# Staged weight preparation and reordered Winograd products in the gate/up phase of both FFNs

A Trainium2 kernel in Tile, reviewed for correctness before it was run.

## The reference

~~~python
import jax, jax.numpy as jnp
from jax import lax
import numpy as np
D_MODEL = 1024
BATCH = 1
SEQ = 1024
DEPTH = 1
N_META = 16
EPS = 1e-6
D_FF = 2816
CHUNK = 64
A_DK = 128
A_DV = 128
A_HEADS = D_MODEL // A_DV
A_CONV = 4
A_WK = A_HEADS * A_DK
A_WV = A_HEADS * A_DV
B_N = 64
B_HEADS = D_MODEL // B_N
B_W = B_HEADS * B_N
W_LORA = 64
AA_LORA = 64
G_LORA = 160
B_GN_EPS = B_N * 1e-5
B_COLS = 3 * B_W + W_LORA + AA_LORA + G_LORA
IN_SIZES = (A_WK, A_WK, A_WV, A_WV, A_HEADS, A_HEADS, B_COLS, D_MODEL, D_MODEL)
IN_TOTAL = sum(IN_SIZES)
kernel_name = "meta_macaron_deltanet_rwkv7_hybrid"
def _offsets(sizes):
    out, acc = [], 0
    for s in sizes[:-1]:
        acc += s
        out.append(acc)
    return out
def _rmsnorm(x, gain):
    xf = x.astype(jnp.float32)
    y = xf * lax.rsqrt(jnp.mean(xf * xf, axis=-1, keepdims=True) + EPS)
    return (y * gain.astype(jnp.float32)).astype(x.dtype)
def _l2norm(x):
    xf = x.astype(jnp.float32)
    return xf * lax.rsqrt(jnp.sum(xf * xf, axis=-1, keepdims=True) + 1e-6)
def _swiglu(x, w_gu, w_down):
    gate, up = jnp.split(x @ w_gu, 2, axis=-1)
    return (jax.nn.silu(gate) * up) @ w_down
def _causal_dwconv(x, w):
    k = w.shape[0]
    return lax.conv_general_dilated(x, w[:, None, :].astype(x.dtype), window_strides=(1,),
                                    padding=[(k - 1, 0)], dimension_numbers=('NWC', 'WIO', 'NWC'),
                                    feature_group_count=x.shape[-1])
def _gated_delta_chunked(q, k, v, beta, g):
    b, h, t, dk = q.shape
    dv = v.shape[-1]
    n = t // CHUNK
    def ch(z):
        return z.reshape((b, h, n, CHUNK) + z.shape[3:])
    q, k, v, beta, g = ch(q), ch(k), ch(v), ch(beta), ch(g)
    g = jnp.cumsum(g, axis=-1)
    kb = k * beta[..., None]
    vb = v * beta[..., None]
    idx = jnp.arange(CHUNK)
    incl = idx[:, None] >= idx[None, :]
    strict = idx[:, None] > idx[None, :]
    diff = g[..., :, None] - g[..., None, :]
    decay = jnp.where(incl, jnp.exp(jnp.where(incl, diff, 0.0)), 0.0)
    m = jnp.where(strict, jnp.einsum('bhncd,bhnsd->bhncs', kb, k) * decay, 0.0)
    eye = jnp.eye(CHUNK, dtype=m.dtype)
    tinv = lax.linalg.triangular_solve(m + eye, jnp.broadcast_to(eye, m.shape), left_side=True,
                                       lower=True, unit_diagonal=True)
    u = jnp.einsum('bhncs,bhnsd->bhncd', tinv, vb)
    wk = jnp.einsum('bhncs,bhnsd->bhncd', tinv, kb * jnp.exp(g)[..., None])
    attn = jnp.einsum('bhncd,bhnsd->bhncs', q, k) * decay
    qg = q * jnp.exp(g)[..., None]
    g_last = g[..., -1]
    k_tail = k * jnp.exp(g_last[..., None] - g)[..., None]
    def step(state, inp):
        u_i, w_i, attn_i, qg_i, kt_i, gl_i = inp
        v_new = u_i - jnp.einsum('bhcd,bhde->bhce', w_i, state)
        o = jnp.einsum('bhcd,bhde->bhce', qg_i, state) + jnp.einsum('bhcs,bhse->bhce', attn_i, v_new)
        state = state * jnp.exp(gl_i)[..., None, None] + jnp.einsum('bhcd,bhce->bhde', kt_i, v_new)
        return state, o
    xs = (jnp.moveaxis(u, 2, 0), jnp.moveaxis(wk, 2, 0), jnp.moveaxis(attn, 2, 0),
          jnp.moveaxis(qg, 2, 0), jnp.moveaxis(k_tail, 2, 0), jnp.moveaxis(g_last, 2, 0))
    s0 = jnp.zeros((b, h, dk, dv), jnp.float32)
    _, o = lax.scan(step, s0, xs)
    return jnp.moveaxis(o, 0, 2).reshape(b, h, t, dv)
def _deltanet_branch(q, k, v, z, beta_pre, alpha_pre, conv_w, log_rate, dt_bias, out_gain):
    bsz, t, _ = q.shape
    qkv = jax.nn.silu(_causal_dwconv(jnp.concatenate([q, k, v], axis=-1), conv_w))
    q, k, v = jnp.split(qkv, [A_WK, 2 * A_WK], axis=-1)
    q = _l2norm(q.reshape(bsz, t, A_HEADS, A_DK)) * (A_DK ** -0.5)
    k = _l2norm(k.reshape(bsz, t, A_HEADS, A_DK))
    v = v.reshape(bsz, t, A_HEADS, A_DV).astype(jnp.float32)
    beta = jax.nn.sigmoid(beta_pre.astype(jnp.float32))
    g = -jnp.exp(log_rate.astype(jnp.float32)) * jax.nn.softplus(
        alpha_pre.astype(jnp.float32) + dt_bias.astype(jnp.float32))
    pad = CHUNK - N_META
    def prep(a):
        a = jnp.pad(a, ((0, 0), (pad, 0)) + ((0, 0),) * (a.ndim - 2))
        return jnp.moveaxis(a, 2, 1)
    o = _gated_delta_chunked(prep(q), prep(k), prep(v), prep(beta), prep(g))
    o = jnp.moveaxis(o, 1, 2)[:, pad:]
    o = o * lax.rsqrt(jnp.mean(o * o, axis=-1, keepdims=True) + EPS) * out_gain.astype(jnp.float32)
    o = o.reshape(bsz, t, A_WV) * jax.nn.silu(z.astype(jnp.float32))
    return o.astype(z.dtype)
def _rwkv7_scan(r, w, k, v, a_vec, b_vec):
    def step(state, inp):
        r_t, w_t, k_t, v_t, a_t, b_t = inp
        sa = jnp.einsum('bhvk,bhk->bhv', state, a_t)
        state = state * w_t[:, :, None, :] + sa[..., None] * b_t[:, :, None, :] \
            + v_t[..., None] * k_t[:, :, None, :]
        return state, jnp.einsum('bhvk,bhk->bhv', state, r_t)
    bsz, t, h, n = r.shape
    xs = tuple(jnp.moveaxis(a, 1, 0) for a in (r, w, k, v, a_vec, b_vec))
    s0 = jnp.zeros((bsz, h, n, n), jnp.float32)
    _, y = lax.scan(step, s0, xs)
    return jnp.moveaxis(y, 0, 1)
def _rwkv7_branch(zb, mu, w0, w_up, a0, a_up, g_up, k_k, k_a, r_k, ln_gain, ln_bias):
    bsz, t, _ = zb.shape
    f32 = jnp.float32
    zf = zb.astype(f32)
    prev = jnp.pad(zf, ((0, 0), (1, 0), (0, 0)))[:, :-1]
    zf = zf + (prev - zf) * mu.astype(f32)
    r, k, v, wd, ad, gd = jnp.split(
        zf, [B_W, 2 * B_W, 3 * B_W, 3 * B_W + W_LORA, 3 * B_W + W_LORA + AA_LORA], axis=-1)
    w_log = -jax.nn.softplus(-(w0.astype(f32) + jnp.tanh(wd) @ w_up.astype(f32))) - 0.5
    decay = jnp.exp(-jnp.exp(w_log))
    a = jax.nn.sigmoid(a0.astype(f32) + ad @ a_up.astype(f32))
    gate = jax.nn.sigmoid(gd) @ g_up.astype(f32)
    hs = (bsz, t, B_HEADS, B_N)
    kk = _l2norm((k * k_k.astype(f32)).reshape(hs))
    k = k * (1.0 + (a - 1.0) * k_a.astype(f32))
    r, k, v, decay, a = r.reshape(hs), k.reshape(hs), v.reshape(hs), decay.reshape(hs), a.reshape(hs)
    y = _rwkv7_scan(r, decay, k, v, -kk, kk * a)
    mean = jnp.mean(y, axis=-1, keepdims=True)
    var = jnp.mean(jnp.square(y - mean), axis=-1, keepdims=True)
    y = (y - mean) * lax.rsqrt(var + B_GN_EPS) * ln_gain.astype(f32).reshape(B_HEADS, B_N) \
        + ln_bias.astype(f32).reshape(B_HEADS, B_N)
    y = y + jnp.sum(r * k * r_k.astype(f32), axis=-1, keepdims=True) * v
    return (y.reshape(bsz, t, B_W) * gate).astype(zb.dtype)
def setup_inputs(seed: int = 0) -> dict:
    key = jax.random.key(seed)
    ks = jax.random.split(key, 32)
    f32 = jnp.float32
    def nrm(k, shape, scale):
        return jax.random.normal(k, shape, f32) * scale
    def gain(k, shape):
        return 1.0 + 0.02 * jax.random.normal(k, shape, f32)
    dt = jnp.exp(jax.random.uniform(ks[8], (DEPTH, A_HEADS), f32, np.log(1e-3), np.log(1e-1)))
    return {
        "x": nrm(ks[0], (BATCH, SEQ, D_MODEL), 1.0),
        "meta_tokens": nrm(ks[1], (N_META, D_MODEL), 1.0),
        "ffn1_norm": gain(ks[2], (DEPTH, D_MODEL)),
        "ffn1_w_gu": nrm(ks[3], (DEPTH, D_MODEL, 2 * D_FF), D_MODEL ** -0.5),
        "ffn1_w_down": nrm(ks[4], (DEPTH, D_FF, D_MODEL), D_FF ** -0.5),
        "mix_norm": gain(ks[5], (DEPTH, D_MODEL)),
        "w_in": nrm(ks[6], (DEPTH, D_MODEL, IN_TOTAL), D_MODEL ** -0.5),
        "a_conv_w": nrm(ks[7], (DEPTH, A_CONV, 2 * A_WK + A_WV), A_CONV ** -0.5),
        "a_log_rate": jnp.log(jax.random.uniform(ks[9], (DEPTH, A_HEADS), f32, 1.0, 16.0)),
        "a_dt_bias": dt + jnp.log(-jnp.expm1(-dt)),
        "a_out_norm": gain(ks[10], (DEPTH, A_DV)),
        "b_shift_mu": jax.random.uniform(ks[11], (DEPTH, B_COLS), f32, 0.0, 1.0),
        "b_w0": jax.random.uniform(ks[12], (DEPTH, B_W), f32, -6.5, -1.5),
        "b_w_up": nrm(ks[13], (DEPTH, W_LORA, B_W), 0.5 * W_LORA ** -0.5),
        "b_a0": nrm(ks[14], (DEPTH, B_W), 0.1),
        "b_a_up": nrm(ks[15], (DEPTH, AA_LORA, B_W), AA_LORA ** -0.5),
        "b_g_up": nrm(ks[16], (DEPTH, G_LORA, B_W), G_LORA ** -0.5),
        "b_k_k": 0.85 + 0.05 * jax.random.normal(ks[17], (DEPTH, B_W), f32),
        "b_k_a": 1.0 + 0.05 * jax.random.normal(ks[18], (DEPTH, B_W), f32),
        "b_r_k": nrm(ks[19], (DEPTH, B_HEADS, B_N), 0.1),
        "b_ln_gain": gain(ks[20], (DEPTH, B_W)),
        "b_ln_bias": nrm(ks[21], (DEPTH, B_W), 0.02),
        "w_out": nrm(ks[22], (DEPTH, D_MODEL, D_MODEL), D_MODEL ** -0.5),
        "ffn2_norm": gain(ks[23], (DEPTH, D_MODEL)),
        "ffn2_w_gu": nrm(ks[24], (DEPTH, D_MODEL, 2 * D_FF), D_MODEL ** -0.5),
        "ffn2_w_down": nrm(ks[25], (DEPTH, D_FF, D_MODEL), D_FF ** -0.5),
        "final_norm": gain(ks[26], (D_MODEL,)),
    }
def reference(x, meta_tokens, ffn1_norm, ffn1_w_gu, ffn1_w_down, mix_norm, w_in, a_conv_w,
              a_log_rate, a_dt_bias, a_out_norm, b_shift_mu, b_w0, b_w_up, b_a0, b_a_up, b_g_up,
              b_k_k, b_k_a, b_r_k, b_ln_gain, b_ln_bias, w_out, ffn2_norm, ffn2_w_gu, ffn2_w_down,
              final_norm):
    bsz = x.shape[0]
    meta = jnp.broadcast_to(meta_tokens[None].astype(x.dtype), (bsz, N_META, D_MODEL))
    h = jnp.concatenate([meta, x], axis=1)
    for l in range(DEPTH):
        h = h + 0.5 * _swiglu(_rmsnorm(h, ffn1_norm[l]), ffn1_w_gu[l], ffn1_w_down[l])
        u = _rmsnorm(h, mix_norm[l])
        aq, ak, av, az, abeta, aalpha, bcols, ga, gb = jnp.split(u @ w_in[l], _offsets(IN_SIZES), axis=-1)
        o_a = _deltanet_branch(aq, ak, av, az, abeta, aalpha, a_conv_w[l], a_log_rate[l],
                               a_dt_bias[l], a_out_norm[l])
        o_b = _rwkv7_branch(bcols, b_shift_mu[l], b_w0[l], b_w_up[l], b_a0[l], b_a_up[l], b_g_up[l],
                            b_k_k[l], b_k_a[l], b_r_k[l], b_ln_gain[l], b_ln_bias[l])
        merged = jax.nn.sigmoid(ga) * o_a + jax.nn.sigmoid(gb) * o_b
        h = h + merged @ w_out[l]
        h = h + 0.5 * _swiglu(_rmsnorm(h, ffn2_norm[l]), ffn2_w_gu[l], ffn2_w_down[l])
    return _rmsnorm(h, final_norm)[:, N_META:]
_drawn_inputs = setup_inputs
def setup_inputs(seed=0):
    import zlib
    import numpy as np
    out = dict(_drawn_inputs(seed))
    spreads = {}
    factors = {'ffn1_norm': 5.68,
     'mix_norm': 3.77,
     'a_out_norm': 30.28,
     'b_w_up': 8.0,
     'b_a0': 6.094,
     'b_k_k': 151.496,
     'b_k_a': 4.226,
     'b_ln_gain': 200.0,
     'b_ln_bias': 200.0,
     'ffn2_norm': 23.717,
     'final_norm': 22.074}
    for name, (base, spread) in spreads.items():
        noise = np.random.default_rng([zlib.crc32(name.encode()), seed]).standard_normal(out[name].shape)
        drawn = base * np.exp(spread * noise) if base else spread * noise
        out[name] = __import__('jax').numpy.asarray(drawn.astype(out[name].dtype))
    for name, factor in factors.items():
        out[name] = (out[name] * factor).astype(out[name].dtype)
    return out
~~~

## The kernel before

This version deadlocked:

~~~text
DeadlockException: Deadlock detected!
Tile wrx_25582 (needed by I-25583, InstDMACopy from kernel.py::286) is waiting for a slot of tag 'wrx' (without tag= or offset=, a tile's tag is its name) of pool 'wx' (bufs=1); all of that tag's slots are held by wrx_25455.
Tile w_25470 (needed by I-25471, InstActivation from kernel.py::125) is waiting for a slot of tag 'w' (without tag= or offset=, a tile's tag is its name) of pool 'wp' (bufs=2); all of that tag's slots are held by w_25414, w_25457.
Tile wraw_25838 (needed by I-25839, InstDMACopy from kernel.py::284) is waiting for a slot of tag 'wraw' (without tag= or offset=, a tile's tag is its name) of pool 'wp' (bufs=2); all of that tag's slots are held by wraw_25580, wraw_25707.
If the tiles on a line above must be live at the same time, raise bufs= for their tag or give some of them another tag.
  line 1188, in kernel: with _tile.TileContext(nc) as tc:
~~~

Parts that the change does not touch are left out, as marked.

~~~python
import math
from contextlib import ExitStack
import numpy as np
import concourse.bass as bass
import concourse.tile as tile
from concourse import mybir
F32 = mybir.dt.float32
F32R = mybir.dt.float32r
AF = mybir.ActivationFunctionType
ALU = mybir.AluOpType
P = 128
D = 1024
KD = D // P
NMETA = 16
SEQ = 1024
T = NMETA + SEQ
DFF = 2816
NF = DFF // P
GROUPS = [6, 6, 5, 5]
SEGS = [(0, 528, 16), (528, 512, 0)]
FULL = 512
CB = 64
NCB = FULL // CB
CA = 128
NCA = FULL // CA
NPAIR = NCB // 2
NBLK = 4 * (2 * NPAIR + NCA)
CDEC = math.exp(-0.5)
EPS = 1e-6
NJ = 8
WB = 2
AHEAD = 1
S1 = 3
HK = KD // 2
HF = NF // 2
NTMP = 8
PK = {}
# ... lines 38 to 43 left out
NPK = _c
CK = {}
# ... lines 46 to 50 left out
NCK = _c
NSB = CK["rsA"][0]
def shape_constants():
# ... lines 54 to 59 left out
    put("ident", np.eye(P))
    blk = (r[:, None] // 64 == r[None, :] // 64).astype(np.float32)
    put("bd", blk)
    put("cmat", np.eye(P) - blk / 64.0)
    i = r[:, None] % 64
    t = np.arange(64)[None, :]
    put("mB", np.concatenate([(i < t), (i <= t)], 1).astype(np.float32))
    put("mA", np.where(r[:, None] <= r[None, :], 0.0, -1e30))
    im = np.arange(64)[:, None] % 32
    put("mBm", (im < np.arange(16)[None, :]).astype(np.float32))
    rs = np.ones(528)
    rs[0] = 0
    rs[16::64] = 0
    put("rsB", np.tile(rs, (P, 1)))
# ... lines 74 to 76 left out
    put("rsA", np.tile(rs, (P, 1)))
# ... lines 78 to 85 left out
def build(tc, nc, a):
    ctx = ExitStack()
    with ctx:
# ... lines 89 to 91 left out
        const = ctx.enter_context(tc.tile_pool(name="const", bufs=1))
        wp = ctx.enter_context(tc.tile_pool(name="wp", bufs=2))
        dram = ctx.enter_context(tc.tile_pool(name="dram", bufs=1, space=bass.MemoryType.DRAM))
# ... lines 95 to 97 left out
        g.ck = const.tile([P, NSB], F32, name="ck")
        nc.gpsimd.dma_start(g.ck[:, :P], a["ck"][:, :P])
        g.pk = const.tile([P, NPK], F32, name="pk")
# ... lines 101 to 106 left out
        for n in ("w0", "a0"):
            nc.vector.tensor_scalar(pv(n), pv(n), -1.0, None, op0=ALU.mult)
        g.C = lambda n: g.ck[:, CK[n][0] : CK[n][0] + CK[n][1]]
        g.V = lambda n, i=0: g.pk[:, PK[n][0] + i : PK[n][0] + i + 1]
        hdr = [dram.tile([KD, P, sn], F32, name=f"hdr{s}") for s, (_, sn, _) in enumerate(SEGS)]
        mdr = [dram.tile([NJ, P, FULL], F32, name=f"mdr{s}") for s in range(2)]
        g.hdr, g.mdr = hdr, mdr
        g.sdr = dram.tile([NJ, 2, P, P], F32, name="sdr")
        g.gdr = [dram.tile([NJ, FULL], F32, name=f"gdr{s}") for s in range(2)]
        g.rdr = dram.tile([P, FULL], F32, name="rdr")
        g.h2dr = dram.tile([KD, P, FULL], F32, name="h2dr")
        g.h3dr = dram.tile([KD, P, FULL], F32, name="h3dr")
        g.hid = dram.tile([NF, P, T], F32, name="hid")
# ... lines 120 to 126 left out
LORA = (56, 57, 58)
USES = {"segment": LORA, "new_b": (48, 40, 32), "new_a": (8, 0, 16), "gates": (24, 59, 67)}
def schedule():
    last = 2 * NJ - 1
    yield "segment", 0
    for act in ("new_b", "new_a", "operands", "inverses"):
        yield act, 0
    for it in range(last + 1):
        if it == NJ - 1:
# ... lines 136 to 140 left out
        for act in order.split():
            if act == "segment":
                yield act, 1
            elif act[-1] == "+":
                yield act[:-1], it + 1
            else:
                yield act, it
REGULAR = "merge_blocks new_b+ new_a+ chains operands+ inverses+ gates finish"
SWITCH = "gates segment new_b+ new_a+ merge_blocks operands+ chains finish inverses+"
FINAL = "gates merge_blocks chains fill finish"
def weight_order():
    def down_order(n):
        f = 0
        for G in GROUPS:
            for _ in range(2 if f + G == NF else 1):
                for m in range(KD):
                    yield f"wdn{n}", (m, slice(None), slice(f, f + G)), G
            f += G
    def tiles(cts, j=0):
        for ct in cts:
            yield "win", (ct + j % NJ,), KD
    yield from down_order(1)
    for act, it in schedule():
        yield from tiles(USES.get(act, ()), 0 if act == "segment" else it)
    for _ in range(2):
        for m in range(KD):
            yield "wout", (m,), KD
    yield from down_order(2)
def fetchw(g):
    name, idx, kk = g.worder[g.wfetched]
    g.wfetched += 1
    raw = g.wp.tile([P, KD, P], F32, name="wraw", tag="wraw", bufs=2)
    g.nc.sync.dma_start(raw[:, :kk, :], g.a[name][idx])
    w = g.wp.tile([P, 2, KD, P], F32R, name="w", tag="w", bufs=WB)
# ... lines 175 to 183 left out
def main_banks(g, w, n, banks=6):
    g.mmctx.close()
    g.mmw = w
    pool = lambda name, bufs: g.mmctx.enter_context(
        g.tc.tile_pool(name=name, bufs=bufs, space=bass.MemoryType.PSUM, reuse_waits="tile"))
    g.mm = pool("mm", n)
    g.mx = pool("mx", banks - n * w)
def mm_tile(g, name, n=512):
    t = g.mm.tile([P, 512 * g.mmw], F32, name=name, tag="mm")
# ... lines 193 to 202 left out
class Rms:
    def __init__(self, g, sq, n, add_on=None):
        self.g, self.sq, self.n, self.acc, self.k = g, sq, n, None, 0
        self.eng = add_on or g.nc.vector
    def square(self, src):
# ... lines 208 to 210 left out
    def add(self, src):
        t = self.square(src)
        if self.acc is not None:
            nxt = self.sq()
            self.eng.tensor_tensor(nxt[:, : self.n], self.acc[:, : self.n], t[:, : self.n], op=ALU.add)
            t = nxt
        self.acc = t
    def finish(self, out, last=None):
        g, nc = self.g, self.g.nc
        ts = [self.acc] + ([] if last is None else [self.square(last)])
        for c0, cn in halves(self.n):
            ps = g.mx.tile([P, 512], F32, name="nps", tag="mx")
# ... lines 223 to 228 left out
def rstd(g, sp, src, n, on_pe):
    nc = g.nc
    rs = sp.tile([P, n], F32, name="nrs", tag="nrs", bufs=2)
    sq = lambda: sp.tile([P, n], F32, name="nsq", tag="nsq", bufs=3)
    if on_pe:
        ps = [g.mx.tile([P, 512], F32, name="nps", tag="mx")[:, :cn] for _, cn in halves(n)]
# ... lines 235 to 249 left out
def first_half(g, sp, hs, gname, n, b, on_pe):
    src = lambda k: hs[k][:, :n]
    rs = rstd(g, sp, src, n, on_pe)
    for k in range(KD):
# ... lines 254 to 256 left out
def second_half(g, sp, hs, gname, n, b, on_pe):
    nc = g.nc
    src = lambda k: hs[k][:, n : 2 * n]
    rs = rstd(g, sp, src, n, on_pe)
    def put(name, k, x):
        split(g, x, b[name][:, k, 0, :], b[name][:, k, 1, :])
    for k in range(HK):
        x11, x12, x22 = hs[k][:, :n], src(k), src(k + HK)
        for i, x in ((k, x12), (k + HK, x22)):
            nc.vector.scalar_tensor_tensor(x, x, g.V(gname, i), rs, op0=ALU.mult, op1=ALU.mult)
        nc.vector.tensor_tensor(x11, x12, x11, op=ALU.subtract)
        t3 = sp.tile([P, n], F32, name="t3", tag="nsq", bufs=3)
        nc.gpsimd.tensor_tensor(t3, x22, x12, op=ALU.subtract)
        nc.vector.tensor_tensor(x12, x22, x11, op=ALU.subtract)
        put("t2", k, x12)
        put("t3", k, t3)
    for k in range(HK):
        put("t1", k, hs[k][:, :n])
    for k in range(HK):
        x21 = hs[k + HK][:, :n]
        nc.gpsimd.tensor_tensor(x21, x21, src(k), op=ALU.subtract)
        put("t4", k, x21)
    for k in range(HK):
        put("22", k, src(k + HK))
def quarters(g, which, p, gu):
    nc = g.nc
    a = g.wp.tile([P, KD, P], F32, name="wraw", tag="wraw", bufs=2)
    nc.sync.dma_start(a, g.a[f"wgu{which}"][p, gu])
    c = g.wx.tile([P, KD, P], F32, name="wrx", tag="wrx")
    nc.sync.dma_start(c, g.a[f"wgu{which}"][p + HF, gu])
    w = {}
    def put(pool, tag, bufs, src, *names):
        t = pool.tile([P, 2, src.shape[1], P], F32R, name=tag, tag=tag, bufs=bufs)
        split(g, src, t[:, 0], t[:, 1])
        for i, n in enumerate(names):
            w[n] = t[:, :, i * HK : (i + 1) * HK]
    a11, a12, a21, a22 = a[:, :HK], a[:, HK:], c[:, :HK], c[:, HK:]
    put(g.wp, "w", WB, a, "11", "12")
    put(g.wx, "w22", 1, a22, "22")
    nc.gpsimd.tensor_tensor(a22, a21, a22, op=ALU.add)
    nc.gpsimd.tensor_tensor(a21, a11, a21, op=ALU.subtract)
    nc.gpsimd.tensor_tensor(a11, a22, a11, op=ALU.subtract)
    nc.gpsimd.tensor_tensor(a12, a12, a11, op=ALU.subtract)
    put(g.wx, "w24", 1, a, "s2", "s4")
    put(g.wp, "w", WB, c, "s3", "s1")
    return w
def gate_up(g, which, n, w, b):
    nc = g.nc
    def product(wn, bn):
        l, r = w[wn], b[bn]
        ps = mm_tile(g, "pg", n)
        for c0, cn in halves(n):
            i = 0
            for k in range(HK):
                for x, y in ((0, 0), (0, 1), (1, 0)):
                    nc.tensor.matmul(ps[:, c0 : c0 + cn], lhsT=l[:, x, k, :], rhs=r[:, k, y, c0 : c0 + cn],
                                     start=i == 0, stop=i == 3 * HK - 1)
                    i += 1
        return ps
    def add(o, x, y, eng=nc.vector):
        eng.tensor_tensor(o, x, y, op=ALU.add)
    with g.tc.tile_pool(name="gs", bufs=1, reuse_waits="tile") as sp:
        tile = lambda name: sp.tile([P, n], F32, name=name, tag="gs", bufs=10)
        for p in range(HF):
            for gu in range(2):
                if (p, gu) == (HF - 1, 1):
                    fetchw(g)
                else:
                    nxt = quarters(g, which, *((p, 1) if gu == 0 else (p + 1, 0)))
                c11, c12, c21, c22 = c = [tile(x) for x in ("c11", "c12", "c21", "c22")]
                nc.scalar.activation(c11, product("11", "11"), AF.Copy)
                add(c12, c11, product("s2", "t2"))
                add(c21, c12, product("s3", "t3"))
                add(c11, c11, product("12", "21"))
                p5 = product("s1", "t1")
                add(c12, c12, p5)
                add(c22, c21, p5)
                add(c21, c21, product("22", "t4"))
                add(c12, c12, product("s4", "22"))
                if gu == 0:
                    gate = c
                    for x in c:
                        g.last_silu = nc.scalar.activation(x, x, AF.Silu)
                else:
                    for i, (x, y) in enumerate(zip(c, gate)):
                        nc.vector.tensor_tensor(x, x, y, op=ALU.mult)
                        nc.sync.dma_start(g.hid[p + HF * (i // 2)][:, i % 2 * n : (i % 2 + 1) * n], x)
                w = nxt
def down(g, sp, hs, which, chunks, hooks, bufs):
    nc = g.nc
    tot = sum(n for _, n in chunks)
    f0 = 0
    for G in GROUPS:
        hid = []
        for f in range(f0, f0 + G):
            raw = sp.tile([P, tot], F32, name="hr", tag="hr", bufs=2)
            nc.sync.dma_start(raw, g.hid[f][:, :tot])
            hd = sp.tile([P, 2, tot], F32R, name="hd", tag="hd", bufs=bufs)
            split(g, raw, hd[:, 0, :], hd[:, 1, :])
            hid.append(hd)
        last = f0 + G == NF
        if last:
            hooks.before_last()
        for ci, cs in enumerate([[c] for c in chunks] if last else [chunks]):
            for m in range(KD):
                wd = loadw(g, f"wdn{which}", m, slice(None), slice(f0, f0 + G))
                for t0, n in cs:
                    pd = mm_tile(g, "pd", n)
                    for c0, cn in halves(n):
                        sl = slice(t0 + c0, t0 + c0 + cn)
                        mm3(g, pd[:, c0 : c0 + cn], wd, G, lambda k: (hid[k][:, 0, sl], hid[k][:, 1, sl]))
                    hv = hs[m][:, t0 : t0 + n]
                    nc.vector.scalar_tensor_tensor(hv, pd, 0.5, hv, op0=ALU.mult, op1=ALU.add)
                if last:
                    hooks.after_block(ci, m)
        f0 += G
def ffn1(g):
    tc, nc = g.tc, g.nc
    n = T // 2
    with ExitStack() as ctx:
        g.wx = ctx.enter_context(tc.tile_pool(name="wx", bufs=1, reuse_waits="tile"))
        bp = ctx.enter_context(tc.tile_pool(name="f1b", bufs=1, side="right", reuse_waits="tile"))
        b = {x: bp.tile([P, HK, 2, n], F32R, name=f"b{x}") for x in ("22", "t4", "t1", "21", "t3", "t2", "11")}
        with tc.tile_pool(name="f1n", bufs=1, reuse_waits="tile") as sp:
            hs = [sp.tile([P, T], F32, name=f"h{k}") for k in range(KD)]
            for s in range(2):
                for k in range(KD):
                    sl = slice(s * n, (s + 1) * n)
                    (nc.sync if s or k % 2 else nc.scalar).dma_start(hs[k][:, sl], g.a["hT"][k][:, sl])
            w = quarters(g, 1, 0, 0)
            nc.sync.dma_start(g.ck[:, P:], g.a["ck"][:, P:NSB])
            first_half(g, sp, hs, "g1", n, b, True)
            second_half(g, sp, hs, "g1", n, b, True)
        gate_up(g, 1, n, w, b)
    xctx = ExitStack()
    with tc.tile_pool(name="f1", bufs=1, reuse_waits="tile") as sp:
        hs = [sp.tile([P, T], F32, name=f"h{k}") for k in range(KD)]
        for k in range(KD):
            nc.scalar.dma_start(hs[k], g.a["hT"][k])
        hooks = K()
        def before_last():
            g.upctx = ExitStack()
            g.up = g.upctx.enter_context(tc.tile_pool(name="up", bufs=1, side="right", reuse_waits="tile"))
            g.un = xctx.enter_context(tc.tile_pool(name="un", bufs=1, side="right", reuse_waits="tile"))
            with tc.issue_after(g.last_silu.ins):
                nc.scalar.preload_act_table_set("natural_log_exp_and_others")
            hooks.rms = [Rms(g, lambda: g.un.tile([P, 528], F32, name="nsq", tag="nsq", bufs=4), n)
                         for _, n, _ in SEGS]
            hooks.todo = []
        def after_block(s, m):
            t0, n, _ = SEGS[s]
            r = hooks.rms[s]
            r.add(hs[m][:, t0 : t0 + n])
            nc.sync.dma_start(g.hdr[s][m], hs[m][:, t0 : t0 + n])
            if m == KD - 1:
                rs = g.un.tile([P, 528], F32, name="nrs", tag="nrs", bufs=2)
                r.finish(rs)
                if s == 0:
                    g.u = []
                    hooks.todo = [(k, rs) for k in range(KD)]
                else:
                    nc.sync.dma_start(g.rdr, rs[:, :n])
            if s == 1:
                k, rs = hooks.todo.pop(0)
                t = g.un.tile([P, 528], F32, name="nt", tag="nt", bufs=3)
                nc.vector.scalar_tensor_tensor(t, hs[k][:, :528], g.V("gm", k), rs, op0=ALU.mult, op1=ALU.mult)
                g.u.append(u_tile(g, t))
        hooks.before_last, hooks.after_block = before_last, after_block
        down(g, sp, hs, 1, [c[:2] for c in SEGS], hooks, 8)
        xctx.close()
def ffn2(g):
    tc, nc = g.tc, g.nc
    n = FULL
    main_banks(g, 1, 6, 8)
    with ExitStack() as ctx:
        g.wx = ctx.enter_context(tc.tile_pool(name="wx", bufs=1, reuse_waits="tile"))
        bp = ctx.enter_context(tc.tile_pool(name="f2b", bufs=1, reuse_waits="tile"))
        b = {x: bp.tile([P, HK, 2, n], F32R, name=f"b{x}") for x in ("11", "21")}
        with tc.tile_pool(name="f2n", bufs=1, reuse_waits="tile") as sp:
            hs = [sp.tile([P, SEQ], F32, name=f"hh{k}") for k in range(KD)]
            for s in range(2):
                for k in range(KD):
                    nc.sync.dma_start(hs[k][:, s * n : (s + 1) * n], g.hdr[1][k] if s else g.h2dr[k])
            first_half(g, sp, hs, "g2", n, b, True)
            for m, ho in wout(g, g.mg, lambda m: hs[m][:, n:]):
                nc.sync.dma_start(g.h3dr[m], ho)
            g.upctx.close()
            bp = ctx.enter_context(tc.tile_pool(name="f2c", bufs=1, side="right", reuse_waits="tile"))
            b.update({x: bp.tile([P, HK, 2, n], F32R, name=f"b{x}") for x in ("22", "t4", "t1", "t3", "t2")})
            w = quarters(g, 2, 0, 0)
            second_half(g, sp, hs, "g2", n, b, False)
        gate_up(g, 2, n, w, b)
    with tc.tile_pool(name="f2", bufs=1, reuse_waits="tile") as sp:
        hs = [sp.tile([P, SEQ], F32, name=f"hh{k}") for k in range(KD)]
        for s in range(2):
            for k in range(KD):
                nc.scalar.dma_start(hs[k][:, s * n : (s + 1) * n], g.h3dr[k] if s else g.h2dr[k])
        hooks = K()
        hooks.before_last = lambda: None
        big = lambda name: sp.tile([P, 4, n], F32, name=name, tag="hd", bufs=8)
        def after_block(s, m):
            blk = lambda k: hs[k][:, s * n : (s + 1) * n]
            if m == 0:
                a = hooks.a = big("fa")
                it = iter(range(100))
                hooks.rms = Rms(g, lambda: a[:, next(it) % 3, :], n)
            if m < KD - 1:
                hooks.rms.add(blk(m))
                return
            rs = hooks.a[:, 3, :]
            hooks.rms.finish(rs, blk(m))
            o4 = [big("fo") for _ in range(s + 1)]
            for k in range(KD):
                o = o4[k // 4 % len(o4)][:, k % 4, :]
                if k % 3 == 2:
                    nc.scalar.activation(o, blk(k), AF.Identity, scale=g.V("gf", k))
                    nc.gpsimd.tensor_tensor(o, o, rs, op=ALU.mult)
                else:
                    nc.vector.scalar_tensor_tensor(o, blk(k), g.V("gf", k), rs, op0=ALU.mult, op1=ALU.mult)
                (nc.sync if k % 2 else nc.scalar).dma_start(g.a["out"][k][:, s * n : (s + 1) * n], o)
        hooks.after_block = after_block
        down(g, sp, hs, 2, [(0, n), (n, n)], hooks, 8)
def middle(g):
    tc, nc = g.tc, g.nc
    g.mmctx.close()
    with ExitStack() as ctx:
        g.ch = ctx.enter_context(tc.tile_pool(name="ch", bufs=2, space=bass.MemoryType.PSUM, reuse_waits="tile"))
        ctx.callback(g.mmctx.close)
        ep = lambda name, bufs=1: ctx.enter_context(tc.tile_pool(name=name, bufs=bufs, reuse_waits="tile"))
# ... lines 486 to 488 left out
        g.carB = ms.tile([P, 27], F32, name="carB")
        g.carA = ms.tile([P, 24, 3], F32, name="carA")
        g.nrate = ms.tile([P, 1], F32, name="nrate")
        nc.scalar.activation(g.nrate[64:72], g.V("lr")[64:72], AF.Exp)
        nc.vector.tensor_scalar(g.nrate[64:72], g.nrate[64:72], -1.0, None, op0=ALU.mult)
        g.BKp = ms.tile([P, NCB // 2, 2, P], F32, name="BKp")
        nc.gpsimd.memset(g.BKp, 0.0)
        g.Yb = [ms.tile([P, 2 * NPAIR, CB], F32, name=f"Yb{i}") for i in range(2)]
        g.Ya = [ms.tile([P, NCA, CA], F32, name=f"Ya{i}") for i in range(2)]
        g.XA = ms.tile([CB, NCA, 2, 2, 16], F32, name="XA")
        g.Ub = ms.tile([115, 32, 32], F32, name="Ub")
        for t in (*g.Yb, *g.Ya, g.XA, g.Ub):
            nc.gpsimd.memset(t, 0.0)
        g.bkpm = ms.tile([P, 2, 64], F32, name="bkpm")
        nc.gpsimd.memset(g.bkpm, 0.0)
        g.bkm = ms.tile([P, 64], F32, name="bkm")
        nc.gpsimd.memset(g.bkm, 0.0)
        g.uvm = [ms.tile([64, P], F32, name=f"uvm{i}") for i in range(2)]
# ... lines 507 to 525 left out
def tmp_tile(g, name, w=528):
    return g.st.tile([P, w], F32, name=name, tag="tmp", bufs=NTMP)
# ... lines 528 to 545 left out
def u_tile(g, src):
    uk = g.up.tile([P, 2, 528], F32R, name="uk", tag="uk", bufs=8)
# ... lines 548 to 557 left out
def wout(g, mg, add):
    for m in range(KD):
        ho = add(m)
        w = loadw(g, "wout", m)
        ps = mm_tile(g, "pwo")
        mm3(g, ps, w, KD, lambda k: (mg[k][:, 0, :FULL], mg[k][:, 1, :FULL]))
        g.nc.vector.tensor_tensor(ho, ps, ho, op=ALU.add)
        yield m, ho
def proj(g, c, ct, full=False):
    w = loadw(g, "win", ct)
    lo, n = (c.off, FULL) if full else (0, c.n)
    ps = mm_tile(g, "pp", n)
    for c0, cn in halves(n):
        sl = slice(lo + c0, lo + c0 + cn)
        mm3(g, ps[:, c0 : c0 + cn], w, KD, lambda k: (c.u[k][:, 0, sl], c.u[k][:, 1, sl]))
    return ps
def shifted(g, c, ct, i, name, tag="tmp"):
    nc, n = g.nc, c.n
    ps = proj(g, c, ct)
    o = g.st.tile([P, 531], F32, name=name, tag=tag, bufs=NTMP if tag == "tmp" else 1)
# ... lines 578 to 591 left out
def lora(g, c):
# ... lines 593 to 597 left out
    c.ws, c.as_ = [g.st.tile([P, 528], F32R, name=x, tag=x)[:, :n] for x in ("ws", "as")]
# ... lines 599 to 603 left out
    c.gd = g.st.tile([P, 2, FULL], F32R, name="gds", tag="gds")
# ... lines 605 to 613 left out
    nc.vector.tensor_tensor(m[sl, :n], m[sl, :n], x[sl, :n], op=ALU.add)
    nc.vector.tensor_scalar(m[sl, :n], m[sl, :n], g.nrate[sl], None, op0=ALU.mult)
    rs = tmp_tile(g, "rsA")[sl, :n]
    nc.sync.dma_start(rs, g.a["ck"][sl, NSB + 16 - off : NSB + 16 - off + n])
    nc.vector.tensor_tensor_scan(c3[sl, :n], rs, m[sl, :n], 0.0, op0=ALU.mult, op1=ALU.add)
    sigm(nc, c3[0:64, :n], c3[0:64, :n], scale=-1.0)
    c.g3 = g.st.tile([96, FULL], F32R, name="g3", tag="g3")
# ... lines 621 to 625 left out
    tk = g.st.tile([P, NCA, 24], F32, name="tk", tag="tk", bufs=2)
    ps = g.mx.tile([P, 512], F32, name="tkp", tag="mx")
# ... lines 628 to 631 left out
    nc.vector.tensor_copy(tk[:, :, 0:16], pv)
    nc.vector.tensor_scalar(tk[:, :, 16:24], pv[:, :, 0:8], -1.0, None, op0=ALU.mult)
    c.tk = tk
    if c.s == 0:
        tkm = g.st.tile([16, 24], F32, name="tkm", tag="tkm")
        ps = g.mx.tile([P, 512], F32, name="tkp2", tag="mx")
        nc.tensor.matmul(ps[:16, :16], lhsT=c3[:, 0:16], rhs=g.C("sel"), start=True, stop=True)
        nc.vector.tensor_copy(tkm[:, 0:16], ps[:16, :16])
        nc.vector.tensor_scalar(tkm[:, 16:24], ps[:16, 0:8], -1.0, None, op0=ALU.mult)
        c.tkm = tkm
        c.c3m = g.st.tile([72, 16], F32, name="c3m", tag="c3m")
# ... lines 643 to 645 left out
def colsum_rsqrt(g, lhsT, sq, out, n, scale, eps, bias=None, pool="mx"):
    nc = g.nc
    for c0, cn in halves(n):
        ps = getattr(g, pool).tile([P, 512], F32, name="cs", tag=pool)
        nc.tensor.matmul(ps[:, :cn], lhsT=lhsT, rhs=sq[:, c0 : c0 + cn], start=True, stop=True)
        nc.scalar.activation(out[:, c0 : c0 + cn], ps[:, :cn], AF.Ln, bias=eps, scale=scale)
    if bias is None:
        nc.scalar.activation(out[:, :n], out[:, :n], AF.Exp, scale=-0.5)
    else:
        nc.scalar.activation(out[:, :n], out[:, :n], AF.Exp, scale=-0.5, bias=bias)
def new_b(g, it):
# ... lines 657 to 662 left out
    fs = slice(off, off + FULL)
    tmp = lambda name, w=528: tmp_tile(g, name, w)
    raw = tmp("upr", 512).rearrange("p (a m) -> p a m", m=P)
    nc.sync.dma_start(raw[:, 0:2, :], g.a["upwa"][j])
    up = st.tile([P, 3, P], F32R, name="up", tag="up")
# ... lines 668 to 671 left out
    for c0, cn in halves(n):
        pw = g.mx.tile([P, 512], F32, name="pw", tag="mx")
# ... lines 674 to 677 left out
        pa = g.mx.tile([P, 512], F32, name="pa", tag="mx")
# ... lines 679 to 686 left out
    EN = sw
# ... lines 688 to 691 left out
    gam = q.gam = st.tile([P, NCB], F32, name="gam", tag="gam", bufs=2)
    nc.gpsimd.tensor_copy(gam.unsqueeze(2), ELx[:, :, CB : CB + 1])
    if meta:
        elm = q.elm = st.tile([P, 17], F32, name="elm", tag="elm", bufs=2)
# ... lines 696 to 698 left out
    UV = q.UV = st.tile([P, NCB, P], F32, name="UV", tag="UV", bufs=2)
    UVq = UV.rearrange("p (a q) m -> p a q m", q=2)
    k = shifted(g, c, 40 + j, 8 + j, "kB")
    ps = g.mx.tile([P, 512], F32, name="vbp", tag="mx")
# ... lines 703 to 708 left out
    if meta:
        ps = g.mx.tile([P, 512], F32, name="vbm", tag="mx")
# ... lines 711 to 721 left out
    BK = q.BK = st.tile([P, NPAIR, 4, CB], F32, name="BK", tag="BK")
    v4 = lambda ap: ap.rearrange("p (a q b) -> p a q b", q=2, b=CB)
    nc.vector.tensor_tensor(BK[:, :, 0:4:3, :], v4(k[:, fs]), v4(EN[:, fs]), op=ALU.mult)
    nc.vector.scalar_tensor_tensor(BK[:, :, 1:3, :], v4(t1[:, fs]), -1.0, v4(EN[:, fs]), op0=ALU.mult, op1=ALU.mult)
    AR = q.AR = st.tile([P, NCB, 2, CB], F32, name="AR", tag="AR", bufs=2)
    nc.vector.tensor_tensor(AR[:, :, 0, :], ch3(kkn[:, fs], CB), ELx[:, :, 0:CB], op=ALU.mult)
    if meta:
        arm = q.arm = st.tile([P, 16], F32, name="arm", tag="arm", bufs=2)
# ... lines 730 to 733 left out
    bv = q.bv = st.tile([P, FULL], F32, name="bv", tag="bv", bufs=2)
    nc.vector.scalar_tensor_tensor(bv, r[:, fs], V("rk", j), k[:, fs], op0=ALU.mult, op1=ALU.mult)
    ps = g.mx.tile([P, 512], F32, name="bon", tag="mx")
# ... lines 737 to 739 left out
def new_a(g, q):
    nc, st, V, c, j, n, off = g.nc, g.st, g.V, q.c, q.j, q.n, q.off
    meta = q.s == 0
    tmp = lambda name, w=528: tmp_tile(g, name, w)
    kq = q.kq = st.tile([P, 2, 528], F32, name="kq", tag="kq", bufs=2)
    for wi, base in ((0, 8), (1, 0), (2, 16)):
# ... lines 746 to 763 left out
        if wi < 2:
            nc.scalar.activation(sg[:, :n], acc[:, :n], AF.Square)
            colsum_rsqrt(g, g.C("ones"), sg, sg, n, 1.0, V("eps"), bias=V("lnq") if wi == 1 else None)
            nc.vector.tensor_tensor(kq[:, wi, :n], acc[:, :n], sg[:, :n], op=ALU.mult)
    Va = q.Va = st.tile([P, NCA, P], F32, name="Va", tag="Va", bufs=2)
    ps = g.mx.tile([P, 512], F32, name="vap", tag="mx")
# ... lines 770 to 772 left out
    if meta:
        vkm = q.vkm = st.tile([16, 2, P], F32, name="vkm", tag="vkm", bufs=2)
        ps = g.mx.tile([P, 512], F32, name="vmp", tag="mx")
        nc.tensor.matmul(ps[:16, 0:P], lhsT=acc[:, 0:16], rhs=g.C("ident"), start=True, stop=True)
        nc.scalar.activation(vkm[:, 0, :], ps[:16, 0:P], AF.Copy)
def operands(g, q):
    nc, st, V, c, j, n, off = g.nc, g.st, g.V, q.c, q.j, q.n, q.off
    meta = q.s == 0
    fs = slice(off, off + FULL)
    tmp = lambda name, w=528: tmp_tile(g, name, w)
    kq, AR, BK = q.kq, q.AR, q.BK
    BKc = BK.rearrange("p a q b -> p (a q b)").rearrange("p (c m) -> p c m", m=P)
    LT = q.LT = st.tile([P, 2, NPAIR, 2, P], F32, name="LT", tag="LT", bufs=2)
    for p in range(NPAIR):
# ... lines 787 to 789 left out
        ps = g.mx.tile([P, 512], F32, name="grb", tag="mx")
# ... lines 791 to 797 left out
    if meta:
        nc.vector.tensor_copy(g.bkpm[0:64, 0, :], g.bkm[0:64, :])
        nc.vector.tensor_copy(g.bkpm[64:128, 1, :], g.bkm[64:128, :])
        ps = g.mx.tile([P, 512], F32, name="gbm", tag="mx")
        for h in range(2):
            nc.tensor.matmul(ps[:64, h * 16 : h * 16 + 16], lhsT=g.bkpm[:, h, :], rhs=q.arm, start=True, stop=True)
        ltm = q.ltm = st.tile([64, 2, 16], F32, name="ltm", tag="ltm", bufs=2)
# ... lines 805 to 807 left out
    E = ch3(tmp("E", 512), CA)
    E2 = ch3(tmp("E2", 512), CA)
    kts = st.tile([P, NCA], F32, name="kts", tag="kts")
# ... lines 811 to 821 left out
    egl = q.egl = st.tile([P, NCA], F32, name="egl", tag="egl", bufs=2)
    nc.gpsimd.tensor_copy(egl.unsqueeze(2), ch3(eg, CA)[:, :, CA - 1 : CA])
    nc.gpsimd.tensor_tensor(E2, E, c.tk[:, :, 16 + j : 17 + j].to_broadcast([P, NCA, CA]), op=ALU.mult)
    attn = q.attn = st.tile([P, NCA, CA], F32, name="attn", tag="attn", bufs=2)
    UA = q.UA = st.tile([P, NCA, CA], F32, name="UA", tag="UA", bufs=1)
    for b in range(2):
        ps = g.mx.tile([P, 512], F32, name="gra", tag="mx")
# ... lines 829 to 836 left out
    if meta:
        gm = g.mx.tile([P, 512], F32, name="gm", tag="mx")
        selh = g.C("ident")[64:72, 64 + j : 65 + j].to_broadcast([8, P])
        nc.tensor.matmul(gm[:16, :16], lhsT=selh[:, :16], rhs=c.c3m[64:72], start=True, stop=True)
        em = q.em = st.tile([16, 3, 16], F32, name="em", tag="em", bufs=2)
        gcm = c.tkm[:, 8 + j : 9 + j]
        nc.vector.tensor_scalar(em[:, 0, :], gm[:16, :16], gcm, None, op0=ALU.subtract)
        nc.vector.tensor_tensor(em[:, 0, :], em[:, 0, :], g.C("mA")[:16, :16], op=ALU.min)
        nc.vector.tensor_scalar(em[:, 1, 0:1], gm[:16, 15:16], gcm, None, op0=ALU.subtract)
        nc.scalar.activation(em[:, 1, 0:1], em[:, 1, 0:1], AF.Exp)
        nc.scalar.activation(em[:, 0, :], em[:, 0, :], AF.Exp)
        gm2 = g.mx.tile([P, 512], F32, name="gm2", tag="mx")
        nc.tensor.matmul(gm2[:16, :16], lhsT=kq[:, 0, 0:16], rhs=kq[:, 0, 0:16], start=True, stop=True)
        nc.vector.tensor_tensor(em[:, 0, :], em[:, 0, :], gm2[:16, :16], op=ALU.mult)
        nc.vector.tensor_scalar(em[:, 2, :], em[:, 0, :], c.tkm[:, 16 + j : 17 + j], None, op0=ALU.mult)
    inverse_inputs(g, q)
    BKt = q.BKt = st.tile([P, NCB, P], F32, name="BKt", tag="BKt", bufs=2)
    for b in range(2):
        ps = g.mx.tile([P, 512], F32, name="bkt", tag="mx")
# ... lines 856 to 858 left out
    if meta:
        btm = q.btm = st.tile([64, P], F32, name="btm", tag="btm")
        ps = g.mx.tile([P, 512], F32, name="btp", tag="mx")
        nc.tensor.matmul(ps[:64, 0:P], lhsT=g.bkm, rhs=g.C("ident"), start=True, stop=True)
        nc.scalar.activation(btm, ps[:64, 0:P], AF.Copy)
    ktl = q.ktl = st.tile([P, NCA, P], F32, name="ktl", tag="ktl", bufs=2)
    ps = g.mx.tile([P, 512], F32, name="ktp", tag="mx")
# ... lines 866 to 868 left out
    if meta:
        vkm = q.vkm
        ps = g.mx.tile([P, 512], F32, name="vmp", tag="mx")
# ... lines 872 to 874 left out
    SA = q.SA = st.tile([P, P], F32, name="SA", tag="SA", bufs=2)
    SB = q.SB = st.tile([P, P], F32, name="SB", tag="SB", bufs=2)
# ... lines 877 to 881 left out
def inverse_inputs(g, q):
    nc = g.nc
    scr = g.dram.tile([NBLK, 32, 32], F32, name="scr", tag="scr", bufs=2)
# ... lines 885 to 892 left out
    if q.s == 0:
        scm = g.dram.tile([3, 16, 16], F32, name="scm", tag="scm", bufs=2)
# ... lines 895 to 900 left out
def inverses(g, q):
    nc, st = g.nc, g.st
    meta = q.s == 0
    U = g.Ub
# ... lines 905 to 907 left out
    scX = g.dram.tile([NBLK, 32, 2, 16], F32, name="scX", tag="scX", bufs=2)
    scY = g.dram.tile([NBLK + 3, 16, 2, 32], F32, name="scY", tag="scY", bufs=2)
    X = st.tile([115, 32, 16], F32, name="Xb", tag="Xb")
    Yt = st.tile([115, 16, 32], F32, name="Yt", tag="Yt")
    tmb = st.tile([115, 144], F32, name="tb", tag="tb")
# ... lines 913 to 928 left out
    Xc = q.Xc = st.tile([P, 12, 2, 16], F32, name="Xc", tag="Xc")
# ... lines 930 to 937 left out
    if meta:
        ym = q.ym = st.tile([48, 3, 16], F32, name="ym", tag="ym")
# ... lines 940 to 942 left out
def merge_blocks(g, q):
# ... lines 944 to 947 left out
    T1 = st.tile([P, 12, 32], F32, name="T1", tag="T1")
    nat = lambda ap: ap.rearrange("p r c -> p c r")
    ps = g.ch.tile([P, 512], F32, name="iv1", tag="ch")
    for t in range(12):
# ... lines 952 to 961 left out
    ps2 = g.ch.tile([P, 512], F32, name="iv2", tag="ch")
# ... lines 963 to 974 left out
    ps3 = g.ch.tile([P, 512], F32, name="iv3", tag="ch")
    T64 = st.tile([P, NCA, 64], F32, name="T64", tag="T1")
# ... lines 977 to 980 left out
    ps4 = g.ch.tile([P, 512], F32, name="iv4", tag="ch")
# ... lines 982 to 985 left out
def chains(g, q):
# ... lines 987 to 989 left out
    S, SB = q.SA, q.SB
    Va, ktl, attn, egl = q.Va, q.ktl, q.attn, q.egl
    kqg = q.kq[:, :, q.off : q.off + FULL]
    LT, UV, AR, BKt = q.LT, q.UV, q.AR, q.BKt
    hs = lambda h: slice(64 * h, 64 * h + 64)
    pt = lambda name: g.ch.tile([P, 512], F32, name=name, tag="ch")
    if meta:
# ... lines 997 to 1000 left out
        rhm = st.tile([48, P], F32, name="rhm", tag="rhB", bufs=1)
# ... lines 1002 to 1009 left out
        for h in range(2):
            nc.vector.tensor_scalar(SB[hs(h), hs(h)], ps[hs(h), :64], q.elm[hs(h), 16:17], None, op0=ALU.mult)
        ps = pt("am1")
        nc.tensor.matmul(ps[:16, :P], lhsT=ym[0:16, 2, :], rhs=q.vkm[:, 0, :], start=True, stop=True)
        vnm = st.tile([16, P], F32, name="vnm", tag="rhA", bufs=1)
# ... lines 1015 to 1019 left out
    yb = q.yb = st.tile([P, FULL], F32, name="yb", tag="yb")
    def chunk_a(i):
# ... lines 1022 to 1024 left out
        rh = st.tile([P, P], F32, name="rhA", tag="rhA", bufs=1)
        nc.vector.tensor_tensor(rh, Va[:, i, :], p1[:, :P], op=ALU.subtract)
        p2 = pt("p2")
        nc.tensor.matmul(p2[:, :P], lhsT=Ya[:, i, :], rhs=rh, start=True, stop=True)
        vn = st.tile([P, P], F32, name="vn", tag="vn", bufs=2)
        nc.scalar.activation(vn, p2[:, :P], AF.Identity, scale=c.tk[:, i, j : j + 1])
        pq = pt("pq")
        nc.tensor.matmul(pq[:, :CA], lhsT=S, rhs=kqg[:, 1, csl], start=True, stop=False)
# ... lines 1033 to 1037 left out
    def chunk_b(i):
# ... lines 1039 to 1044 left out
        rh = st.tile([P, P], F32, name="rhB", tag="rhB", bufs=1)
        nc.vector.tensor_copy(rh[bs], p1[bs, :P])
        p2 = pt("b2")
        for h in range(2):
            nc.tensor.matmul(p2[bs, hs(h)], lhsT=Yb[bs, 2 * p + h, :], rhs=rh[bs, hs(h)], start=True, stop=True)
        nc.scalar.activation(UV[bs, i, :], p2[bs, :P], AF.Copy)
        p3 = pt("b3")
        for h in range(2):
# ... lines 1053 to 1058 left out
        sg = st.tile([P, P], F32, name="sgam", tag="sgam", bufs=1)
        nc.gpsimd.tensor_scalar(sg, SB, gam, None, op0=ALU.mult)
        for h in range(2):
            nc.vector.scalar_tensor_tensor(SB[hs(h), hs(h)], p3[hs(h), :64], gam[hs(h)], sg[hs(h), hs(h)],
# ... lines 1063 to 1071 left out
def gates(g, q):
# ... lines 1073 to 1075 left out
    up = st.tile([P, 3, P], F32R, name="ug", tag="ug")
# ... lines 1077 to 1081 left out
    zg = q.zg = st.tile([P, FULL], F32, name="zg", tag="zg")
# ... lines 1083 to 1085 left out
    gs = st.tile([P, FULL], F32, name="gs", tag="ro")
# ... lines 1087 to 1089 left out
    gg = q.gg = st.tile([P, FULL], F32, name="gg", tag="gg")
# ... lines 1091 to 1096 left out
def finish(g, q):
# ... lines 1098 to 1100 left out
    ro = st.tile([P, FULL], F32, name="ro", tag="ro")
# ... lines 1102 to 1106 left out
    rg = st.tile([P, FULL], F32, name="rg", tag="ro")
# ... lines 1108 to 1117 left out
ACTIONS = {"new_a": new_a, "operands": operands, "inverses": inverses, "merge_blocks": merge_blocks, "chains": chains,
           "gates": gates, "finish": finish, "fill": fill}
def layout(inp):
    f = lambda n: np.asarray(inp[n])
    A = np.ascontiguousarray
    out = {}
    h = np.concatenate([f("meta_tokens"), f("x")[0]], 0)
    out["hT"] = A(h.T).reshape(KD, P, T)
    def gu(w):
        return A(w.reshape(KD, P, 2, NF, P).transpose(3, 2, 1, 0, 4))
    def down(w):
        return A(w.reshape(NF, P, KD, P).transpose(2, 1, 0, 3))
    out["wgu1"], out["wdn1"] = gu(f("ffn1_w_gu")[0]), down(f("ffn1_w_down")[0])
    out["wgu2"], out["wdn2"] = gu(f("ffn2_w_gu")[0]), down(f("ffn2_w_down")[0])
    w = f("w_in")[0]
    z = lambda n: np.zeros((D, n), w.dtype)
    q, be, al, B, ga, gb = np.split(w, [4096, 4104, 4112, 7472, 8496], axis=1)
    win = np.concatenate([q, B[:, :3200], B[:, 3200:3328], B[:, 3328:3360], be, z(24), al, z(56), ga, gb], 1)
    out["win"] = A(win.reshape(KD, P, 75, P).transpose(2, 1, 0, 3))
    out["wout"] = A(f("w_out")[0].reshape(KD, P, KD, P).transpose(2, 1, 0, 3))
    wu, au, gup = f("b_w_up")[0], f("b_a_up")[0], f("b_g_up")[0]
    t = lambda m: m.reshape(m.shape[0], NJ, P).transpose(1, 0, 2)
    dup = lambda m: np.concatenate([m, m], 0)
    out["upwa"] = A(np.stack([t(dup(wu)), t(dup(au))], 2))
    g3 = np.concatenate([gup[P:]] * 3 + [np.zeros_like(gup[P:])], 0)
    out["upg"] = A(np.stack([t(gup[:P]), t(g3)], 2))
    pk = np.zeros((P, NPK), np.float32)
    def put(name, v, w=None):
        o, ww = PK[name]
        v = np.asarray(v)
        pk[: v.shape[0], o : o + ww] = v
    col = lambda v: np.asarray(v).reshape(-1, P).T
    put("g1", col(f("ffn1_norm")[0]))
    put("gm", col(f("mix_norm")[0]))
# ... lines 1152 to 1178 left out
def kernel(**inputs):
# ... lines 1180 to 1184 left out
    a = {k: nc.dram_tensor(f"in_{k}", v.shape, mybir.dt.from_np(v.dtype), kind="ExternalInput").ap()
         for k, v in arrays.items()}
    a["out"] = nc.dram_tensor("out_0_dram", (KD, P, SEQ), F32, kind="ExternalOutput").ap()
# ... lines 1188 to 1193 left out
~~~

## The change

The change aims to remove the slot deadlock in `gate_up`. `quarters` becomes a generator, so the next weight quarters are split in four stages, placed between the products. The seven products are reordered so that the `11,12` and `s2,s4` tiles are used up earlier, and `w22` gets a second buffer because its stage precedes the current `22·t4`. The two initial calls run every stage at once through `all_steps`.

~~~diff
--- before.py
+++ after.py
@@ -290,16 +290,25 @@
         split(g, src, t[:, 0], t[:, 1])
         for i, n in enumerate(names):
             w[n] = t[:, :, i * HK : (i + 1) * HK]
     a11, a12, a21, a22 = a[:, :HK], a[:, HK:], c[:, :HK], c[:, HK:]
+    yield w
     put(g.wp, "w", WB, a, "11", "12")
-    put(g.wx, "w22", 1, a22, "22")
+    yield
+    put(g.wx, "w22", 2, a22, "22")
     nc.gpsimd.tensor_tensor(a22, a21, a22, op=ALU.add)
     nc.gpsimd.tensor_tensor(a21, a11, a21, op=ALU.subtract)
     nc.gpsimd.tensor_tensor(a11, a22, a11, op=ALU.subtract)
     nc.gpsimd.tensor_tensor(a12, a12, a11, op=ALU.subtract)
+    yield
     put(g.wx, "w24", 1, a, "s2", "s4")
+    yield
     put(g.wp, "w", WB, c, "s3", "s1")
+    yield
+def all_steps(q):
+    w = next(q)
+    for _ in q:
+        pass
     return w
 def gate_up(g, which, n, w, b):
     nc = g.nc
     def product(wn, bn):
@@ -318,22 +327,31 @@
     with g.tc.tile_pool(name="gs", bufs=1, reuse_waits="tile") as sp:
         tile = lambda name: sp.tile([P, n], F32, name=name, tag="gs", bufs=10)
         for p in range(HF):
             for gu in range(2):
+                step = lambda: None
                 if (p, gu) == (HF - 1, 1):
                     fetchw(g)
                 else:
-                    nxt = quarters(g, which, *((p, 1) if gu == 0 else (p + 1, 0)))
+                    q = quarters(g, which, *((p, 1) if gu == 0 else (p + 1, 0)))
+                    nxt = next(q)
+                    step = lambda: next(q)
                 c11, c12, c21, c22 = c = [tile(x) for x in ("c11", "c12", "c21", "c22")]
                 nc.scalar.activation(c11, product("11", "11"), AF.Copy)
+                p2 = product("12", "21")
+                step()
                 add(c12, c11, product("s2", "t2"))
+                add(c11, c11, p2)
                 add(c21, c12, product("s3", "t3"))
-                add(c11, c11, product("12", "21"))
+                step()
+                add(c12, c12, product("s4", "22"))
+                p4 = product("22", "t4")
+                step()
                 p5 = product("s1", "t1")
+                add(c22, c21, p5)
+                add(c21, c21, p4)
                 add(c12, c12, p5)
-                add(c22, c21, p5)
-                add(c21, c21, product("22", "t4"))
-                add(c12, c12, product("s4", "22"))
+                step()
                 if gu == 0:
                     gate = c
                     for x in c:
                         g.last_silu = nc.scalar.activation(x, x, AF.Silu)
@@ -382,9 +400,9 @@
             for s in range(2):
                 for k in range(KD):
                     sl = slice(s * n, (s + 1) * n)
                     (nc.sync if s or k % 2 else nc.scalar).dma_start(hs[k][:, sl], g.a["hT"][k][:, sl])
-            w = quarters(g, 1, 0, 0)
+            w = all_steps(quarters(g, 1, 0, 0))
             nc.sync.dma_start(g.ck[:, P:], g.a["ck"][:, P:NSB])
             first_half(g, sp, hs, "g1", n, b, True)
             second_half(g, sp, hs, "g1", n, b, True)
         gate_up(g, 1, n, w, b)
@@ -442,9 +460,9 @@
                 nc.sync.dma_start(g.h3dr[m], ho)
             g.upctx.close()
             bp = ctx.enter_context(tc.tile_pool(name="f2c", bufs=1, side="right", reuse_waits="tile"))
             b.update({x: bp.tile([P, HK, 2, n], F32R, name=f"b{x}") for x in ("22", "t4", "t1", "t3", "t2")})
-            w = quarters(g, 2, 0, 0)
+            w = all_steps(quarters(g, 2, 0, 0))
             second_half(g, sp, hs, "g2", n, b, False)
         gate_up(g, 2, n, w, b)
     with tc.tile_pool(name="f2", bufs=1, reuse_waits="tile") as sp:
         hs = [sp.tile([P, SEQ], F32, name=f"hh{k}") for k in range(KD)]
~~~

## The check

The check is the build for the chip, then a run in the instruction-level simulator with its race detector on. The run must end, and the outputs must be finite and agree with the reference within bounds. The ways it can end:

A. it passes
B. a data race: two accesses to the same memory (SBUF, PSUM or DRAM) that nothing orders, a PSUM bank conflict among them
C. a semaphore race: a wait that different increments can meet, or an increment or clear that is not ordered with a wait and can change what the wait sees
D. deadlock or hang: instructions wait on each other for ever, whether the build finds the cycle, the simulator stops, or the run times out
E. NaN or inf turns up in an output or on the way
F. wrong values: finite, but they differ from the reference by more than the check allows
G. a read of memory that was never written or still holds another tile's data, or an access out of bounds
H. the build refuses the kernel: no space, an operand or instruction that the hardware rules do not allow, or a check of the builder such as low-precision accumulation
I. the chip stops the program with an error

## The review, before the run

**Old deadlock.** The ids place it in ffn2.
- `wrx_25455`, `w_25457` and `w_25470` belong to `quarters(g, 2, 0, 0)`. `w_25457` holds `11,12` and `w_25470` is to hold `s3,s1`.
- `w_25414` was created about one `wout` step earlier. With `AHEAD = 1` it is most likely the first `wdn2` tile, prefetched by the last `loadw` of `wout` and held until `down`. `loadw` is not shown, so this is inferred.
- That leaves one usable `w` slot in ffn2. The old order ran `s3·t3` before `12·21`. PSUM tiles of tag `mm` are first written in code order, so `12·21` could not overtake. The `11,12` tile never released and `s3,s1` never got a slot.

**`w` tag after the change, worst case of one slot.** Write Qk for the weights of group k.
- The products now run 11, 12, s2, s3, s4, 22, s1.
- Q0's `11,12` is free after the second product. Q0's `s3,s1` then takes the slot and frees it after `s1·t1`.
- Q1's `11,12` follows, and so on by induction. `s2`/`s4` come from `w24` and `22` from `w22`, so nothing before `s3·t3` needs the blocked tile.
- Q1's first split is written before Q0's remaining products and must be passed by them. The old message shows the scheduler looking that far ahead: `wraw_25838` is two groups later.
- `second_half` does not read Q0's `s3,s1`, so the blocked split in `all_steps` does not hold it up.
- The last group's `fetchw(g)` takes the slot after Q21's `s1·t1`. In ffn1 both slots are free, which is easier.

**Other tags.**
- `wrx` (1): released by the `s3,s1` split, which precedes the next use.
- `wraw` (2): released by the `w24` split.
- `w24` (1): step 3 follows `s2·t2` and `s4·22`.
- `w22` (2): step 2 precedes `product("22","t4")`, and the second buffer covers it.
- `gs` (10): first writes stay c11, c12, c21, c22. Four gate tiles plus four current tiles leave two spare, and the gate tiles are released by earlier code.

**PSUM.** `p2` waits until `c12` has read `c11`. `p4` waits until `c22` has read `c21`. Each needs two live `mm` tiles. ffn2 has six. ffn1's call is not shown, but its tiles take two banks and two or three should exist. Each add has one PSUM input, as the Vector engine requires.

**Generator.** The priming `next(q)` emits the DMAs and yields `w`. Four `step()` calls reach the four later yields, so no `StopIteration` occurs. `q` is rebound only in the next iteration, so the lambda is sound. The dict is full before `w = nxt`. The in-place updates of `a` still follow the `11,12` and `22` splits.

**Algebra.** `c12 = c11 + P6` reads `c11` before `p2` is added. `c21 = c12 + P7` reads `c12` before `s4·22` and `p5`. `c22 = c21 + p5` reads `c21` before `p4`. `t4` is B21−T2, so adding it is correct. Only the rounding order moves.

**Races and uninitialised reads.** All new orderings are ordinary tile dependencies, and no manual semaphore appears. `hid` traffic is unchanged.

**SBUF space, bytes per partition, ffn1 while `f1n` is open.**
- `wp`: 8192 + 16384 = 24576.
- `wx`: 4096 + 8192 + 8192 = 20480, which is 4096 more than before.
- `f1b`: 7 × 16640 = 116480.
- `f1n`: 33280 + 4160 + 6240 = 43680.
- Sum: 205216. `ck` is about 1328 columns (5312) and `pk` roughly 1 KB, giving about 211.6 KB.
- The Trainium skill's SBUF page leaves about 208 KiB (212992), so it fits with little over 1 KB to spare. The exact widths of `ck` and `pk` are hidden.
- ffn2: 24576 + 20480 + 32768 + 43008 + 81920 = 202752, which is looser.

**Least trust.** The SBUF margin in ffn1 comes first. Next is the single usable `w` slot in ffn2, which relies on the scheduler passing blocked splits.

Chances: A 71%, B 3%, C 1%, D 9%, E 1%, F 5%, G 1%, H 8%, I 1%.

Forecast: A

## The result

The version passed the check.

## Why

**Where the old cycle sat.** An old `quarters` call makes 20 ids if a `split` is two instructions. That count puts the last `w` tile 17 ids after `wraw`. From 25453 it gives `w_25457` for `"11", "12"` and `w_25470` for `"s3", "s1"`, and both numbers are printed.

A `gu == 0` trip with n = 512 makes 127 ids: 20 for `quarters`, 4 `c` tiles, 91 for seven products, 1 copy, 7 adds and 4 Silus. A `gu == 1` trip makes 131. The steps 25580 to 25707 and 25707 to 25838 match, so 25580 opens a `gu == 0` trip. The gap of 127 before it is not a `gu == 1` trip, so the call at 25453 is `quarters(g, 2, 0, 0)`, before the loop of `ffn2`.

**The cycle.** In code order the holder `w_25457` comes first and the waiter `w_25470` follows in the same call. Trip (0, 0) then wrote `product("s3", "t3")` before `product("12", "21")`. The waiter needed the holder's slot, and the holder's last read was 12·21. That product's `mm` tile could not be written before the one of s3·t3, and s3·t3 needed the waiter. The second slot was held by `w_25414`, so no slot was left.

**What opens it.** `p2 = product("12", "21")` now stands before s3·t3. The `"11", "12"` tile is released, `"s3", "s1"` takes the slot and frees it after `p5 = product("s1", "t1")`. The next group's `"11", "12"` follows. One free `w` slot is enough for every trip. Left after s3·t3, 12·21 would close the cycle again.

The next group's blocked splits do not stop the current products. The old message shows the scheduler working past a blocked split: `wraw_25580` and `wraw_25707` held slots while I-25471 waited.

**PSUM.** `p2` stays live until `add(c11, c11, p2)`, which must follow the read of `c11` in `add(c12, c11, product("s2", "t2"))`. That takes two `mm` tiles at once, and one slot would deadlock. `main_banks(g, 1, 6, 8)` gives six in `ffn2`. The count in `ffn1` is left out, and the pass shows it suffices.

**Values.** `c12` takes P1+P6 before `c11` gains `p2`. `c21` reads `c12` before s4·22 and `p5` are added. `add(c22, c21, p5)` precedes `add(c21, c21, p4)`. Swapping that last pair would put `p4` into `c22`, with finite wrong values.

**Generator.** One priming `next(q)` and four `step()` calls meet five yields. Without the closing `yield`, the fourth call would raise StopIteration. The dict is filled before `w = nxt`. The in-place sums on `a` and `c` still follow the splits that read the raw quarters.

**Space.** The second `w22` buffer costs 4096 bytes per partition, and the build accepted it.

**Not settled.** The order of tiles within tag `w` is the same before and after, so by the code the product order alone breaks this cycle. Reordering without the generator, or without the second `w22` buffer, is not run. That `w_25414` is a prefetched `wdn2` tile is inferred, since `loadw` is left out.

## On a chip

The run time and the exact rounding on a chip remain open. The ScalarE page says activations come from tables with per-function error budgets; nothing shown gives a chip run or a timing for the new order.

## The review in hindsight

The forecast was right. The deciding step was the reading of the old message: 12·21 could not overtake s3·t3 because `mm` tiles are first written in code order, so "The `11,12` tile never released". From there the review traced tag `w` with one usable slot through every group instead of trusting that two were free.

One step was stated more firmly than it was worked out. "The ids place it in ffn2" came without the count, though 127 and 131 ids per trip can be derived from the code and match the message. The review also never separated the parts of the change. Its own remark that the next group's first split "must be passed by them" shows that, with one usable slot, staging still leaves a blocked split ahead of the current products; the `put` calls for tag `w` come in the same order before and after, so by the code the moved product breaks the cycle.

The SBUF sum and the `ffn1` bank count rested on left-out lines, were marked so, and proved harmless.

## What to carry to other kernels

When a deadlock message lists a waiter and holders of one tag, find the holder's last reader and ask whether something that needs the waiter stands before it in code order. Count the slots with tiles prefetched for a later phase included, because one held across the whole loop turns `bufs=2` into one. When products are reordered to free a slot, recheck each in-place sum for reads that must come first, and count the PSUM tiles that are now live together.
